# A change to a kernel

A Trainium2 kernel in raw Bass. Each change is traced through the code before it is run; then its result is given, and at the end why.

## The inputs

From the reference program:

~~~python
D_MODEL = 1024
BATCH = 1
SEQ = 256
DEPTH = 2
HEAD_DIM = 64
N_HEADS = D_MODEL // HEAD_DIM
N_KV_HEADS = 4
GROUP = N_HEADS // N_KV_HEADS
ROPE_THETA = 10000.0
RMS_EPS = 1e-6
NEG_INF = -1e30
POS_INF = 1e30
IDX_HEADS = 8
IDX_DIM = HEAD_DIM
DSA_TOPK = 256
DSA_Q_BLOCK = 128
CMP_LEN = 32
CMP_STRIDE = 16
CMP_HIDDEN = 256
SLC_LEN = 64
SLC_TOPN = 16
WINDOW = 512
NSA_Q_BLOCK = 64
N_NSA_BRANCH = 3
D_FF = 256 * ((8 * D_MODEL // 3 + 255) // 256)
N_EXPERTS = 8
TOP_K_EXPERTS = 2
D_FF_EXPERT = 7 * D_MODEL // 2
N_A_LAYERS = max(1, DEPTH // 2)
N_B_LAYERS = DEPTH - N_A_LAYERS
N_DENSE_LAYERS = (DEPTH + 1) // 2
N_MOE_LAYERS = DEPTH // 2
A_WIDTHS = (N_HEADS * HEAD_DIM, N_KV_HEADS * HEAD_DIM, N_KV_HEADS * HEAD_DIM, IDX_HEADS * IDX_DIM, IDX_DIM, IDX_HEADS)
A_IN = sum(A_WIDTHS)
B_IN = N_HEADS * HEAD_DIM + N_NSA_BRANCH * N_HEADS
KV_WIDTH = 2 * N_NSA_BRANCH * N_KV_HEADS * HEAD_DIM
F32 = jnp.float32
DEPTH_2 = 1
GRID_W = 64
CTX_LEN = 256
D_MIX = D_MODEL
def setup_inputs(seed=0):
    out = dict(first_inputs(seed))
    for name, value in second_inputs(seed + 1).items():
        if name != "x":
            out[name + "_2"] = value
    return out
def setup_inputs(seed=0):
    import zlib
    import numpy as np
    out = dict(_drawn_inputs(seed))
    spreads = {}
    factors = {'kv_gain': 3.488,
     'b_kv_ada': 8.0,
     'g_post_ffn_2': 4.748,
     'conv_b_2': 8.0,
     'mlstm_skip_2': 3.585,
     'b_router_group_2': 2.72,
     'b_router_expert_2': 8.0}
    for name, (base, spread) in spreads.items():
        noise = np.random.default_rng([zlib.crc32(name.encode()), seed]).standard_normal(out[name].shape)
        drawn = base * np.exp(spread * noise) if base else spread * noise
        out[name] = jnp.asarray(drawn.astype(out[name].dtype))
    for name, factor in factors.items():
        out[name] = (out[name] * factor).astype(out[name].dtype)
    return out
~~~

## The kernel

This version passes the check below. Parts that the changes do not touch are left out, as marked.

~~~python
import math
from contextlib import ExitStack
import numpy as np
import concourse.bass as bass
from concourse import mybir
F32 = mybir.dt.float32
I32 = mybir.dt.int32
ACT = mybir.ActivationFunctionType
ALU = mybir.AluOpType
AX = mybir.AxisListType.X
P = 128
D = 1024
KT = D // P
T = 256
NT = T // P
HD = 64
# ... lines 17 to 20 left out
NCMP = 15
D_FF = 2816
E1 = 8
F1 = 3584
E2 = 16
F2 = 512
# ... lines 27 to 32 left out
TAKEN = -3e38
SCALE = HD ** -0.5
NSLOT = 6
# ... lines 36 to 42 stand in the diff
    ("inv", 1), ("rank", E2), ("bwd", 1),
    ("before", P), ("iota", 96), ("part", 1), ("part64", 1),
    ("attn_gain", 2 * KT), ("ffn_gain", 2 * KT), ("kv_gain", KT), ("final_gain", KT),
    ("g_pre_mix", KT), ("g_post_mix", KT), ("g_pre_ffn", KT), ("g_post_ffn", KT),
    ("b_ada", 96), ("b_kv_ada", 16), ("b_ada_2", 48), ("c", KT), ("c2", KT * 2),
    ("router", KT * E1), ("router2", KT * 20), ("brouter2", 20), ("pe_k", 16), ("pe_v", 16),
# ... lines 49 to 54 stand in the diff
    for name, w in pack:
        off[name] = (n, w)
        n += w
# ... lines 58 to 60 left out
def program(nc, A, out):
    with ExitStack() as ctx:
        def sb(name, shape, dt=F32):
            return ctx.enter_context(nc.sbuf_tensor(name, shape, dt))
        def sem(name):
            return ctx.enter_context(nc.semaphore(name))
        def b3v(ap):
            return ap.rearrange("p (s n) -> p s n", s=2)
        ring = sb("ring", [P, NSLOT, SLOT])
        pack = sb("pack", [P, NPACK])
        posi = sb("posi", [P, T], I32)
# ... lines 72 to 85 left out
        tmp = sb("tmp", [P, 2, 512])
        cols = sb("cols", [P, 96])
        small = sb("small", [P, 12, 48])
        psum = ctx.enter_context(nc.psum_tensor("psum", [P, 8, 512], F32))
        def pk(name, *dims):
            o, w = OFF[name]
            ap = pack[:, o:o + w]
            if dims:
                ap = ap.rearrange(f"p (a b) -> p a b", a=dims[0])
            return ap
        def ar(o, n):
            return arena[:, o:o + n]
# ... lines 98 to 120 left out
        sg = ar(8192, 1024).rearrange("p (i a n) -> p i a n", i=2, a=2)
        hid = ar(9216, 1024).rearrange("p (i a n) -> p i a n", i=2, a=2)
# ... lines 123 to 146 left out
        flat = uT.rearrange("p a n -> p (a n)")
# ... lines 148 to 160 left out
        land = [sem(f"landed{i}") for i in range(NSLOT)]
        s_acc = sem("columns_weighted"); s_sums = sem("columns_summed")
        s_rsum = sem("row_sums"); s_rcopy = sem("row_sums_taken"); s_row = sem("modulation_row"); s_rowc = sem("modulation_row_taken")
        class Mix:
            def __init__(self, tag, E, F, N, nland, tab, few):
# ... lines 166 to 171 stand in the diff
                self.g, self.sg, self.u = sem(f"{tag}_gates_done"), sem(f"{tag}_silu_done"), sem(f"{tag}_ups_done")
                self.hid, self.dn = sem(f"{tag}_hidden_ready"), sem(f"{tag}_downs_done")
                self.s = sem(f"{tag}_scattered")
                self.yA, self.yV = sem(f"{tag}_rows_low"), sem(f"{tag}_rows_high")
                self.selg, self.v = sem(f"{tag}_scatter_ready"), sem(f"{tag}_vector_steps")
                self.slots = []
                self.land = [sem(f"{tag}_landed{i}") for i in range(nland)]
                self.tab = tab
                flat = uT.rearrange("p a n -> p (a n)")
                self.xg = flat[:, 0:KT * N].rearrange("p (k n) -> p k n", k=KT)
                self.silu = ar(8192, 8 * N).rearrange("p (i n) -> p i n", i=2)
                self.hidden = ar(8960, 8 * N).rearrange("p (i n) -> p i n", i=2)
                self.sums = ar(0, KT * N).rearrange("p (k n) -> p k n", k=KT)
# ... lines 185 to 193 stand in the diff
        vec = sem("vector_steps")
        consts = sem("consts_ready")
        s_cact = sem("c_activated")
# ... lines 197 to 213 left out
        s_a = sem("choices_ready"); s_tab = sem("tables_ready")
# ... lines 215 to 223 left out
        ident = pk("ident")
        stream, turn = [], list(range(NSLOT))
        landed = [0] * NSLOT
        place, freed = {}, {}
# ... lines 228 to 230 left out
        def add(name, src, a, b, rel=None, slot=None):
# ... lines 232 to 263 left out
        def add_ffn_in(c):
            f0, f1 = 512 * c, min(512 * c + 512, D_FF)
            end = -(-f1 // 256)
# ... lines 267 to 299 left out
        mix[0].slots = [next_slot() for _ in range(3)]
        HELD = next_slot()
        for n in range(2):
# ... lines 303 to 314 stand in the diff
            if n >= FIRST:
                freed[nm] = (s_acc, n + 1 - FIRST)
        jobs = []
        taken = {"A": 0, "V": 0}
        took_sem = {"A": act_took, "V": dve_took}
# ... lines 320 to 338 left out
        def bc(ap, a):
            return ap.rearrange("p (a n) -> p a n", a=1).to_broadcast([ap.shape[0], a, ap.shape[1]])
# ... lines 341 to 379 left out
        def _(pe):
            def chunk(name):
                slot, val, a, b = place[name]
                pe.wait_ge(land[slot], val)
# ... lines 384 to 451 left out
            def attention(kind, ks, vs, extra=None):
                units, base = att_units(kind), att_base[kind]
# ... lines 454 to 513 left out
            def ffn(names, half, ntot, X, base, ahead, between):
                def down(h):
                    dchunk = names[h // 2][2]
                    pe.wait_ge(s_hid, half + h + 1)
# ... lines 518 to 531 left out
                for h in range(ntot):
                    if h % 2 == 0:
                        ffn.g = names[h // 2][0]()
                    if half + h >= 2:
                        pe.wait_ge(s_sg, half + h - 1)
# ... lines 537 to 545 left out
                    if half + h >= 2:
                        pe.wait_ge(s_hid, half + h - 1)
# ... lines 548 to 571 left out
            def routing(m, X):
# ... lines 573 to 581 left out
                a, E = small[:, 0:2, 0:M.E], M.E
# ... lines 583 to 586 left out
                pe.matmul(b[:, 2 * E:3 * E], ones[:], a[:, 1, :], start=False, stop=True).then_inc(res, 1)
                settle()
                for bank, o in ((3, 46), (2, 54)):
                    if o == 54:
                        keep_busy(2, 0)
                        pe.wait_ge(s_lg, m + 1)
                    for q in range(4):
# ... lines 594 to 605 stand in the diff
            def first_mixture():
                M = mix[0]
                N, CH = M.N, M.CH
                wg, wu = (slot_view(M.slots[r], KT, 512) for r in range(2))
                wd = slot_view(M.slots[2], 4, D)
                def block(out, w, x, c0, **kw):
                    for hc in range(2):
# ... lines 613 to 619 left out
                pe.wait_ge(s_tab, 1)
                def tile(q, W):
                    pe.wait_ge(M.xgA, q + 1)
                    pe.wait_ge(M.xgV, q + 1)
# ... lines 624 to 626 left out
                    with pe.Fori(0, CH) as c:
                        n = q * CH + c
                        for k in range(KT):
                            if k % 4 == 0:
                                pe.wait_ge(M.land[k // 4], n * 16 + 16)
# ... lines 632 to 636 left out
                        for k in range(KT):
                            if k % 4 == 0:
                                pe.wait_ge(M.land[2 + k // 4], n * 16 + 16)
# ... lines 640 to 643 left out
                        pe.wait_ge(M.sg, n + 1)
# ... lines 645 to 649 left out
                        for f in range(4):
                            if f in (0, 3):
                                pe.wait_ge(M.hid, n * 2 + (1 if f == 0 else 2))
                            if f % 2 == 0:
                                pe.wait_ge(M.land[4 + f // 2], n * 16 + 16)
# ... lines 655 to 657 left out
                            if f % 2:
                                mm.then_inc(M.dn, 1)
# ... lines 660 to 665 left out
                    mm.then_inc(M.tr, 1)
# ... lines 667 to 675 left out
                last = pe.value_load(M.tab[0:1, TABLE:TABLE + 1], min_val=0, max_val=TABLE - 2)
                wide = pe.value_load(M.tab[0:1, TABLE + 1:TABLE + 2], min_val=1, max_val=TABLE - 2)
                with pe.Fori(0, wide) as q:
                    tile(q, N)
                with pe.Fori(wide, last + 1) as q:
                    tile(q, M.few)
# ... lines 682 to 690 stand in the diff
                            r, j = HD * half, k + KT // 2 * half
                            mm = pe.matmul(psum[:, 4 + j // 2, T * (j % 2):T * (j % 2) + T],
                                           rows_by_slot[r:r + HD, P * k:P * k + P], M.selG[r:r + HD, :], start=False,
                                           stop=False, skip_group_check=True)
                    mm.then_inc(M.s, 1)
                pe.wait_ge(M.sel, 1)
                pe.wait_ge(*mark["byt"][-1])
                gather(M)
# ... lines 699 to 739 stand in the diff
                pe.wait_ge(M.yV, done)
                pe.wait_ge(M.selg, done)
# ... lines 742 to 1018 left out
            def head_scores(j):
                both, one = key_blocks(j)
# ... lines 1021 to 1032 left out
            def head_sums(j):
                both, one = key_blocks(j)
# ... lines 1035 to 1078 left out
            for n in range(2):
                w = chunk(f"out2.{n}")
                for i in range(2):
# ... lines 1082 to 1086 left out
                    for m, (jj, k) in enumerate(steps):
                        if first and k < 4:
                            pe.wait_ge(s_m, k + 1)
                        X = sq[:, k, :] if k < 4 else uf[:, k - 4, :]
                        mm = pe.matmul(b[:, T * jj:T * jj + T], w[:, k, 256 * i + P * jj:256 * i + P * jj + P], X,
                                       start=(m == 0 if first else k == 0), stop=(k == (3 if first else KT - 1)),
                                       skip_group_check=True)
# ... lines 1094 to 1122 left out
        def _(act):
# ... lines 1124 to 1138 left out
            def activate_c():
                act.wait_ge(s_pack, 16)
                co = OFF["c"][0]
                act.activation(cact[:], pack[:, co:co + 3 * KT], ACT.Silu).then_inc(s_cact, 1)
            def h_pairs(v):
                return lambda i: (s_hT, 4 * v - 3 + i)
            def shift(dst, s, signal=None):
# ... lines 1146 to 1149 left out
                if signal is not None:
                    act.wait_ge(s_shift, shift.n)
                    act.sem_inc(signal, 1)
            shift.n = 0
            def raws(r, rows=P, n=2):
# ... lines 1155 to 1160 left out
                act.activation(raw[0:rows, r % 2, 0:n, :], b[0:rows, 0:n, :], ACT.Copy).then_inc(act_took, 1)
# ... lines 1162 to 1168 left out
            def attention(kind):
                units, base, heads = att_units(kind), att_base[kind], {"dsa": 0, "nsa": 4}[kind]
                n = len(units)
                def exponentials(u):
                    L = units[u][3]
                    x = expo[u % 3].rearrange("p (j n) -> p j n", j=4)
                    act.wait_ge(s_scored, base + u + 1)
# ... lines 1176 to 1180 left out
                def turned_copy(u):
                    L = units[u][3]
                    nk, w = -(-L // P), min(P, L)
                    act.wait_ge(s_turn, base + u + 1)
                    act.activation(expoT[u % 2][0:w, 0:4 * P * nk].rearrange("p (a n) -> p a n", a=nk), turned(w, nk),
                                   ACT.Copy).then_inc(s_turned, 1)
                def row_copy(c):
                    r = 32 * (c % 3)
                    act.wait_ge(s_row, c + 1)
                    act.activation(mod_rows[c // 3][r:r + 2, :], psum[r:r + 2, 0, :], ACT.Copy).then_inc(s_rowc, 1)
                def heads_copy(g):
                    act.wait_ge(s_oT, heads + g + 1)
                    act.activation(oT[:, 2 * g:2 * g + 2, :], b3(psum[:, 1 + g, :], 2), ACT.Copy).then_inc(s_otook, 1)
# ... lines 1194 to 1203 left out
            def silu(half, n):
                for h in range(n):
                    act.wait_ge(s_g, half + h + 1)
                    if half + h >= 2:
                        act.wait_ge(s_hid, half + h - 1)
                    act.activation(sg[:, h % 2], b3(psum[:, h % 2, :], 2), ACT.Silu).then_inc(s_sg, 1)
            def top(n):
                act.wait_ge(s_top, n)
                act.activation(small[:, 5:7, 0:1], small[:, 5:7, 0:1], ACT.Exp).then_inc(s_e, 1)
            def routing(m):
# ... lines 1214 to 1222 left out
                for i in range(4):
                    ins = act.activation(b3(psum[:, 4 + i, :], 4), bc(zeros[:], 4), ACT.Copy)
                ins.then_inc(s_zero, 1)
                for i, (bank, dst) in enumerate(((3, wrow), (2, grow))):
# ... lines 1227 to 1233 stand in the diff
            def clear_low():
                act.activation(b3(psum[:, 2, :], 4), bc(zeros[:], 4), ACT.Copy).then_inc(mix[0].clA, 1)
            def first_mixture():
                M = mix[0]
                N, CH = M.N, M.CH
# ... lines 1239 to 1242 left out
                act.wait_ge(s_tab, 1)
                last = act.value_load(M.tab[0:1, TABLE:TABLE + 1], min_val=0, max_val=TABLE - 2)
                with act.Fori(0, last + 1) as q:
                    with act.Fori(0, CH) as c:
                        n = q * CH + c
                        act.wait_ge(M.g, n * 2 + 2)
                        act.activation(M.silu[:, 0, :], psum[:, 0, 0:4 * N], ACT.Silu).then_inc(M.sg, 1)
                    act.wait_ge(M.dn, q * (2 * CH) + 2 * CH)
                    act.activation(M.sums[:, 0:4, :], psum[:, 2, 0:4 * N].rearrange("p (k n) -> p k n", k=4),
                                   ACT.Copy).then_inc(M.ytA, 1)
                    act.wait_ge(M.gath, q + 2)
                    inputs(M)
                    act.wait_ge(M.tr, q + 1)
# ... lines 1256 to 1258 left out
            def second_mixture():
                M = mix[1]
                act.sem_inc(M.yA, 1)
# ... lines 1262 to 1271 stand in the diff
                    by_slot(M)
                return last + 2
            act.dma_start(posi[:], A["positions"][0:1, :].to_broadcast([P, T])).then_inc(s_pos, 16)
            norm(hT, h_pairs(1))
            for p in range(FIRST // 2):
                copy_job("mrow", tmp[:, p, :], lambda b: b)
# ... lines 1278 to 1304 left out
            for q, (r, m) in enumerate(rounds()):
                act.wait_ge(s_rsum, q + 1)
                act.activation(sum_rows[r][0:32 * m, :], psum[0:32 * m, 1 + q % 3, :], ACT.Copy).then_inc(s_rcopy, 1)
# ... lines 1308 to 1316 left out
            for n in range(2):
                b = next_job(act, "w1", "A")
                terms = cols[:, 88 + 2 * n:90 + 2 * n]
                act.activation(terms, b[:, 60:136:75], ACT.Copy).then_inc(s_pe, 1)
# ... lines 1321 to 1347 left out
            for i in range(2):
                act.wait_ge(s_xc, 2 * i + 2)
                act.activation(xm[:, 2 * i:2 * i + 2, 1, 1:1 + T], b3(psum[:, 6 + i, :], 2), ACT.Copy).then_inc(s_xctook, 1)
            for i in range(2):
                copy_job("xm", xm[:, 2 * i:2 * i + 2, 0, 1:1 + T], lambda b: b3(b, 2))
            for i in range(2):
                b = next_job(act, "z", "A")
                act.activation(zs[:, 2 * i:2 * i + 2, :], b3(b, 2), ACT.Silu).then_inc(act_took, 1)
# ... lines 1356 to 1380 left out
            for j in range(8):
                both, one = key_blocks(j)
# ... lines 1383 to 1420 left out
        def _(dve):
            count = {}
            def V(ins, s=None):
                s = s or vec
                count[s] = count.get(s, 0) + 1
                ins.then_inc(s, 1)
                dve.wait_ge(s, count[s])
# ... lines 1428 to 1430 left out
            tt, ts, stt = dve.tensor_tensor, dve.tensor_scalar, dve.scalar_tensor_tensor
# ... lines 1432 to 1483 left out
            def residual(gate, before=None):
                for i in range(4):
# ... lines 1486 to 1491 left out
                    dve.sem_inc(s_hT, 1)
# ... lines 1493 to 1500 left out
            def attention(kind, masks, gate=None):
                units, base = att_units(kind), att_base[kind]
                nbr = 3 if gate is not None else 1
                def scored(u):
                    g, t, br, L = units[u]
                    dve.wait_ge(s_qk, base + u + 1)
# ... lines 1507 to 1509 left out
                def combine(u):
                    g, t, br, L = units[u]
                    dve.wait_ge(s_pv, base + u + 1)
# ... lines 1513 to 1530 left out
                    if nbr == 1:
                        dve.sem_inc(s_o, 1)
# ... lines 1533 to 1539 left out
            def ffn_static(half, n):
                for h in range(n):
                    dve.wait_ge(s_sg, half + h + 1)
                    dve.wait_ge(s_u, half + h + 1)
                    if half + h >= 2:
                        dve.wait_ge(s_dn, half + h - 1)
# ... lines 1546 to 1553 left out
            def selection(M, step):
                iota = pk("iota")[:, 0:M.N]
                for t in range(NT):
                    ins = ts(M.pick[:, t, :], iota, cols[:, G1 + t:G1 + t + 1], None, ALU.is_equal)
                step(ins)
                for t in range(NT):
# ... lines 1560 to 1566 stand in the diff
                ts(slot_no, slot_no, float(M.N), None, ALU.add).then_inc(M.v, 1)
            def first_mixture(gate):
                M = mix[0]
                N, CH, STEPS = M.N, M.CH, 4
                dve.sem_inc(M.s, 1)
                dve.wait_ge(s_grt, 2)
                last = dve.value_load(M.tab[0:1, TABLE:TABLE + 1], min_val=0, max_val=TABLE - 2)
# ... lines 1574 to 1579 left out
                with dve.Fori(0, last + 1) as q:
# ... lines 1581 to 1591 left out
                    with dve.Fori(0, CH) as c:
                        n = q * CH + c
                        dve.wait_ge(M.sg, n + 1)
                        dve.wait_ge(M.ua, n + 1)
                        tt(M.hidden[:, 0, 0:3 * N], M.silu[:, 0, 0:3 * N], psum[:, 1, 0:3 * N], ALU.mult).then_inc(M.hid, 1)
                        dve.wait_ge(M.u, n * 2 + 2)
                        tt(M.hidden[:, 0, 3 * N:4 * N], M.silu[:, 0, 3 * N:4 * N], psum[:, 0, 4 * N:5 * N],
                           ALU.mult).then_inc(M.hid, 1)
                    dve.wait_ge(M.v, q * STEPS + STEPS)
                    dve.wait_ge(M.dn, q * (2 * CH) + 2 * CH)
# ... lines 1602 to 1604 left out
                    dve.wait_ge(M.tr, q + 1)
# ... lines 1606 to 1608 left out
                add_sums(gate, lambda i: dve.wait_ge(s_sumb, last * 3 + (i + 1)) if i < 3 else dve.wait_ge(M.s, last + 2))
            def second_mixture():
                M = mix[1]
                N, STEPS = M.N, 4
                S = 2 * N
                dve.wait_ge(s_grt, 4)
                V(dve.memset(M.selG[0:S, :], 0.0))
# ... lines 1616 to 1622 stand in the diff
                    k = [0]
                    def step(ins):
                        k[0] += 1
                        ins.then_inc(M.v, 1)
                        dve.wait_ge(M.v, q * STEPS + k[0])
                    dve.wait_ge(M.gath, q + 1)
# ... lines 1629 to 1636 stand in the diff
                    dve.wait_ge(M.v, q * STEPS + STEPS)
                    dve.wait_ge(M.gath, q + 2)
                    inputs(M)
                    dve.wait_ge(M.dn, q + 1)
                    dve.tensor_copy(rows_by_slot[N:2 * N, 0:512], psum[N:2 * N, 3, :]).then_inc(M.yV, 1)
                dve.wait_ge(M.s, last + 2)
            def add_sums(gate, bank_done):
                for j in range(KT):
# ... lines 1645 to 1648 left out
                    if j % 2:
                        V(ins)
                        dve.sem_inc(s_hT, 1)
                dve.sem_inc(s_y, 1)
# ... lines 1653 to 1660 left out
            def top2(m, lg, factor=None):
                M = mix[m]
                E, N = M.E, M.N
                shape = [P, NT, E]
                a, w, l2 = (small[:, o:o + 2, 0:E] for o in (0, 7, 9))
# ... lines 1666 to 1674 left out
                V(ts(p1, small[:, 5:7, 0:1], 1.0, None, ALU.add))
                V(dve.reciprocal(p1, p1))
                if factor is not None:
                    V(tt(p1, p1, factor, ALU.mult))
                V(tt(p2, p1, small[:, 5:7, 0:1], ALU.mult))
                b = next_job(dve, "rank", "V")
# ... lines 1681 to 1689 stand in the diff
                    V(dve.memset(tiles[:, E:E + 1], 0.0))
                    V(ts(base[:, 0:E], tiles[:, E:2 * E], -1.0, 1.0, ALU.mult, ALU.add))
                    V(tt(tiles[:, 0:E], tiles[:, 0:E], base[:, 0:E], ALU.mult))
# ... lines 1693 to 1699 stand in the diff
                    V(tt(l2[:, 0, :], l2[:, 0, :], tiles[:, E:2 * E], ALU.mult))
# ... lines 1701 to 1712 stand in the diff
                V(dve.tensor_reduce(table.rearrange("p (i a) -> p i a", a=1), past, AX, ALU.add))
                V(ts(table, table, float(rows - 1), None, ALU.min))
                if M.few:
                    V(ts(less, table, float(E), -float(E), ALU.is_ge, ALU.mult))
                    V(tt(table, table, less, ALU.add))
                    V(dve.tensor_copy(M.tab[:, TABLE + 1:TABLE + 2], incl[:, E - 1:E]))
# ... lines 1719 to 1731 left out
            dve.sem_inc(s_hT, 4)
# ... lines 1733 to 1739 left out
            dve.sem_inc(s_mod, 1)
# ... lines 1741 to 1759 left out
            dve.sem_inc(s_ang, 1)
# ... lines 1761 to 1982 left out
            def norm_residual(n, X, g):
                dve.wait_ge(*mark["ms"][n])
                V(dve.reciprocal(rstd[:], root[:]))
                dve.sem_inc(s_norm, 1)
                V(tt(xn[:], X[:], bc(rstd[:], KT), ALU.mult))
                for k in range(KT):
                    ins = stt(hT[:, k, :], xn[:, k, :], g[:, k:k + 1], hT[:, k, :], ALU.mult, ALU.add)
                    if k % 2:
                        V(ins)
                        dve.sem_inc(s_hT, 1)
# ... lines 1993 to 2020 left out
            for t in range(NT):
                for g in range(2):
                    stt(rows_out[:, t, 512 * g:512 * g + 512], psum[:, 2 * t + g, :], cols[:, t:t + 1],
                        rows_h[:, t, 512 * g:512 * g + 512], ALU.mult, ALU.add).then_inc(s_fin, 1)
        @block.gpsimd
        def _(pool):
            base = att_base["nsa"]
            for u, (g, t, br, L) in enumerate(att_units("nsa")):
# ... lines 2029 to 2031 left out
                o = rows_o[:, t, T * g:T * g + T]
                pool.wait_ge(s_pvread, base + u + 1)
# ... lines 2034 to 2039 stand in the diff
            def load(name, src=None, wait=True):
                slot, _, a, b = place[name]
                src = src if src is not None else SRC[name]
                if wait and occupant[slot] is not None:
                    sp.wait_ge(*freed[occupant[slot]])
                occupant[slot] = name
                sp.dma_start(ring[:, slot, 0:a * b].rearrange("p (a b) -> p a b", a=a), src).then_inc(land[slot], 16)
            SRC = dict(stream)
            names = [n for n, _ in stream]
            sp.dma_start(hT[:], A["x_t"][:, :, :]).then_inc(s_x, 16)
# ... lines 2050 to 2060 stand in the diff
                M = mix[0]
                return (M.g, M.u, M.dn)[i // 2], q * (2 * M.CH) + (2 * c + i % 2 + 1)
            M = mix[0]
            CH = M.CH
            for i in range(6):
                if i % 2 == 0:
                    sp.wait_ge(*freed[occupant[M.slots[i // 2]]])
# ... lines 2068 to 2070 left out
            sp.wait_ge(s_tab, 1)
            last = sp.value_load(M.tab[0:1, TABLE:TABLE + 1], min_val=0, max_val=TABLE - 2)
            with sp.Fori(0, last) as q:
                e = sp.value_load(M.tab[0:1, bass.ds(q, 1)], min_val=0, max_val=E1 - 1)
                for c in range(CH - 1):
                    for i in range(6):
                        sp.wait_ge(*granule_used(q, c, i))
                        granule(e, c + 1, i)
                e = sp.value_load(M.tab[0:1, bass.ds(q + 1, 1)], min_val=0, max_val=E1 - 1)
                for i in range(6):
                    sp.wait_ge(*granule_used(q, CH - 1, i))
                    granule(e, 0, i)
            e = sp.value_load(M.tab[0:1, bass.ds(last, 1)], min_val=0, max_val=E1 - 1)
            for c in range(CH - 1):
                for i in range(6):
                    sp.wait_ge(*granule_used(last, c, i))
                    granule(e, c + 1, i)
            for r in range(3):
                occupant[M.slots[r]] = f"first{r}"
                freed[f"first{r}"] = granule_used(last, CH - 1, 2 * r + 1)
# ... lines 2091 to 2098 stand in the diff
                    sp.wait_ge(s_m, 4)
                    sp.wait_ge(*mark["fT"][1])
# ... lines 2101 to 2111 stand in the diff
                sp.wait_ge(s_fin, i + 1)
                sp.dma_start(out[0].rearrange("(t p) n -> p t n", p=P)[:, t, 512 * g:512 * g + 512],
                             rows_out[:, t, 512 * g:512 * g + 512]).then_inc(s_out, 16)
            sp.wait_ge(s_out, 64)
def constants():
    C = {}
# ... lines 2118 to 2122 left out
    end = 16 * np.arange(NCMP)[None, None, :] + 31
# ... lines 2124 to 2130 left out
    C["iota"] = np.tile(np.arange(96), (P, 1))
# ... lines 2132 to 2211 left out
    A = {n: nc.dram_tensor(f"in_{n}", a.shape, mybir.dt.from_np(a.dtype), kind="ExternalInput").ap()
         for n, a in arrays.items()}
# ... lines 2214 to 2217 left out
~~~

## The check

Each version is built for the chip and then run in the instruction-level simulator with its race detector on. The run must end, and the outputs must be finite and agree with the reference within bounds. A version can fail by a data race, a semaphore race, a deadlock, NaN or inf, wrong values, a read of memory that it has not written, or a refusal by the build. The simulator fills memory that was never written with NaN and refuses most reads of bytes that still belong to an earlier tile.

## Change 1, to the kernel above

~~~diff
--- before.py
+++ after.py
@@ -36,7 +36,11 @@
 SLOT = 4096
 RR = (1, 2, 3, 4, 5)
 TABLE = 32
-assert E2 + 2 * T // 64 < TABLE
+LAST = 2 * TABLE + E2
+ROUND = 12582912.0
+FLOOR = 31 / 64
+SUB = 32
+assert E2 // 2 + 2 * T // SUB < TABLE
 PACK = [
     ("ident", 128),
     ("causal", NT * T), ("cmpneg", NT * NCMP), ("cmp01", NT * NCMP),
@@ -49,6 +53,7 @@
     ("w2k", 2 * P), ("w2v", 2 * HD), ("conv_w", 12), ("conv_b", 4), ("norm_w", 4), ("skip", 4),
     ("wblk", 3 * 4 * 4), ("wif", 12 * 2 * 8), ("bif", 2),
 ]
+WEIGHTS2 = ("w_gate_2", "w_up_2", "w_down_2")
 PACK2 = [("anticausal", NT * T), ("blkmask", 32), ("dftc", 2 * P), ("dftt", NT * T), ("dfts", NT * T), ("wfour", 4 * P)]
 def offsets(pack):
     off, n = {}, 0
@@ -166,6 +171,7 @@
                 self.E, self.N, self.CH = E, N, F // 512
                 self.halves = N == HD
                 self.few = few
+                self.gat, self.gbank = (256, (1, 0)) if N == HD else (0, (0, 1))
                 self.tiles_max = -(-T // N)
                 self.sel, self.gath = sem(f"{tag}_selection_ready"), sem(f"{tag}_gathered")
                 self.xgA, self.xgV = sem(f"{tag}_inputs_low"), sem(f"{tag}_inputs_high")
@@ -185,9 +191,11 @@
                 self.pick = score[:, 0:NT, 0:N]
                 self.selG = prob[:, 0, :]
                 self.ua = sem(f"{tag}_ups_of_three_done")
+                self.gB, self.uB = sem(f"{tag}_odd_gates_done"), sem(f"{tag}_odd_ups_done")
+                self.ht, self.odd = sem(f"{tag}_hidden_turned"), sem(f"{tag}_odd_slot_free")
                 self.clA, self.clV = sem(f"{tag}_cleared_low"), sem(f"{tag}_cleared_high")
                 self.ytA, self.ytV, self.tr = sem(f"{tag}_sums_low"), sem(f"{tag}_sums_high"), sem(f"{tag}_transposed")
-        mix = [Mix("m1", E1, F1, 96, 6, posi[:, 0:64], 80), Mix("m2", E2, F2, 64, 3, posi[:, 64:128], 0)]
+        mix = [Mix("m1", E1, F1, 96, 6, posi[:, 0:64], 80), Mix("m2", E2, F2, 64, 6, posi[:, 64:192], 0)]
         by_token = sq.rearrange("p a n -> p (a n)").rearrange("p (t n) -> p t n", t=NT)
         res = sem("results")
         act_took = sem("act_took"); dve_took = sem("dve_took")
@@ -303,12 +311,12 @@
             add_cols(f"win2.{n}", A["w_in_2"], 512 * n, 512 * n + 512)
         held = ring[:, HELD, :]
         act2 = held[:, 0:2048].rearrange("p (a n) -> p a n", a=4)
-        rows_h, rows_out = (ring[:, mix[0].slots[i], 0:2048].rearrange("p (t n) -> p t n", t=NT) for i in (1, 2))
+        rows_h, rows_out = (ar(o, 2048).rearrange("p (t n) -> p t n", t=NT) for o in (11296, 3072))
         AFTER_MOE1 = len(stream)
         add_cols("win2.2", A["w_in_2"], 1024, 1536)
         for n in range(2):
             add_cols(f"out2.{n}", A["w_out_2"], 512 * n, 512 * n + 512)
-        mix[1].slots = turn[0:3]
+        mix[1].slots = list(turn)
         def slot_view(slot, a, b):
             return ring[:, slot, 0:a * b].rearrange("p (a b) -> p a b", a=a)
         for n, nm in enumerate([f"ada0.{c}" for c in range(12)] + [f"{n}.{c}" for n, _, c in ada_rest]):
@@ -594,12 +602,15 @@
                         mm = pe.matmul(psum[:, bank, P * q:P * q + P], cols[:, o + q:o + q + 1].to_broadcast([P, P]), ident,
                                        start=True, stop=True)
                     mm.then_inc(s_gr, 1)
-            def gather(M):
+            def gather(M, before_high=None):
                 N = M.N
                 for k in range(KT):
+                    if k == 4 and before_high:
+                        before_high()
                     for t in range(NT):
                         for hc in range(2):
-                            mm = pe.matmul(psum[HD * hc:HD * hc + HD, k // 4, N * (k % 4):N * (k % 4) + N],
+                            o = M.gat + N * (k % 4)
+                            mm = pe.matmul(psum[HD * hc:HD * hc + HD, M.gbank[k // 4], o:o + N],
                                            by_token[:, t, P * k + HD * hc:P * k + HD * hc + HD], M.pick[:, t, :],
                                            start=(t == 0), stop=(t == NT - 1), skip_group_check=True)
                 mm.then_inc(M.gath, 1)
@@ -682,9 +693,14 @@
             def second_mixture():
                 M = mix[1]
                 N = M.N
-                def chunk_of(q, r):
-                    pe.wait_ge(M.land[r], q * 16 + 16)
-                    return slot_view(M.slots[r], *((KT, 512) if r < 2 else (4, D)))
+                w = [slot_view(M.slots[3 * s + r], *((KT, 512) if r < 2 else (4, D))) for s in range(2) for r in range(3)]
+                def inward(s, r):
+                    for k in range(KT):
+                        for f in range(4):
+                            mm = pe.matmul(psum[SUB * f:SUB * f + SUB, r, P * s:P * s + P], M.xg[:, k, SUB * s:SUB * s + SUB],
+                                           w[3 * s + r][:, k, P * f:P * f + P], start=(k == 0), stop=(k == KT - 1),
+                                           skip_group_check=True)
+                    return mm
                 def scatter():
                     for k in range(KT // 2):
                         for half in range(2):
@@ -699,41 +715,40 @@
                 pe.wait_ge(s_zero, 2)
                 pe.wait_ge(s_grt, 4)
                 pe.wait_ge(s_tab, 2)
-                last = pe.value_load(M.tab[0:1, TABLE:TABLE + 1], min_val=0, max_val=TABLE - 2)
+                last = pe.value_load(M.tab[0:1, LAST:LAST + 1], min_val=0, max_val=TABLE - 2)
                 with pe.Fori(0, last + 1) as q:
-                    w = chunk_of(q, 0)
+                    even = pe.value_load(M.tab[0:1, bass.ds(q * 2, 1)], min_val=16, max_val=8 * E2)
+                    odd = pe.value_load(M.tab[0:1, bass.ds(q * 2 + 1, 1)], min_val=16, max_val=8 * E2)
                     pe.wait_ge(M.xgA, q + 1)
                     pe.wait_ge(M.xgV, q + 1)
-                    for f in range(4):
-                        for k in range(KT):
-                            for hc in range(2):
-                                o = P * f + HD * hc
-                                mm = pe.matmul(psum[HD * hc:HD * hc + HD, 0, N * f:N * f + N], w[:, k, o:o + HD],
-                                               M.xg[:, k, :], start=(k == 0), stop=(k == KT - 1),
-                                               skip_group_check=True)
-                    mm.then_inc(M.g, 1)
-                    w = chunk_of(q, 1)
-                    for f in range(4):
-                        for k in range(KT):
-                            for hc in range(2):
-                                o = P * f + HD * hc
-                                mm = pe.matmul(psum[HD * hc:HD * hc + HD, 1, N * f:N * f + N], w[:, k, o:o + HD],
-                                               M.xg[:, k, :], start=(k == 0), stop=(k == KT - 1),
-                                               skip_group_check=True)
-                    mm.then_inc(M.u, 1)
+                    pe.wait_ge(M.land[0], even)
+                    inward(0, 0).then_inc(M.g, 1)
+                    pe.wait_ge(M.land[3], odd)
+                    inward(1, 0).then_inc(M.gB, 1)
+                    pe.wait_ge(M.land[1], even)
+                    inward(0, 1).then_inc(M.u, 1)
+                    pe.wait_ge(M.land[4], odd)
+                    inward(1, 1).then_inc(M.uB, 1)
                     pe.wait_ge(M.yA, q + 1)
                     pe.wait_ge(M.yV, q + 1)
                     pe.wait_ge(M.selg, q + 1)
                     scatter()
+                    pe.wait_ge(M.hid, q + 1)
+                    for s in range(2):
+                        mm = pe.transpose(psum[:, 0, P * s:P * s + P], M.hidden[:, 0, P * s:P * s + P], ident)
+                    mm.then_inc(M.tr, 1)
                     pe.wait_ge(M.sel, q + 2)
-                    pe.wait_ge(M.hid, q + 1)
-                    gather(M)
-                    w = chunk_of(q, 2)
+                    gather(M, lambda: pe.wait_ge(M.ht, q + 1))
+                    pe.wait_ge(M.land[2], even)
+                    pe.wait_ge(M.land[5], odd)
                     for f in range(4):
                         for half in range(2):
-                            mm = pe.matmul(psum[HD * half:HD * half + HD, 2 + half, :], M.hidden[:, 0, N * f:N * f + N],
-                                           w[:, f, 512 * half:512 * half + 512], start=(f == 0), stop=(f == 3),
-                                           skip_group_check=True)
+                            for s in range(2):
+                                r = HD * half + SUB * s
+                                mm = pe.matmul(psum[r:r + SUB, 2 + half, :],
+                                               M.hidden[:, 1, P * s + SUB * f:P * s + SUB * f + SUB],
+                                               w[3 * s + 2][:, f, 512 * half:512 * half + 512], start=(f == 0), stop=(f == 3),
+                                               skip_group_check=True)
                     mm.then_inc(M.dn, 1)
                 done = last + 2
                 pe.wait_ge(M.yA, done)
@@ -1227,7 +1242,7 @@
                     act.wait_ge(s_gr, 2 * m + i + 1)
                     act.activation(dst, psum[:, bank, :], ACT.Copy).then_inc(s_grt, 1)
             def inputs(M):
-                act.activation(M.xg[:, 0:4, :], psum[:, 0, 0:4 * M.N].rearrange("p (k n) -> p k n", k=4),
+                act.activation(M.xg[:, 0:4, :], psum[:, M.gbank[0], M.gat:M.gat + 4 * M.N].rearrange("p (k n) -> p k n", k=4),
                                ACT.Copy).then_inc(M.xgA, 1)
             def by_slot(M):
                 act.activation(rows_by_slot[0:M.N, 0:512], psum[0:M.N, 2, :], ACT.Copy).then_inc(M.yA, 1)
@@ -1262,10 +1277,12 @@
                 act.wait_ge(M.gath, 1)
                 inputs(M)
                 act.wait_ge(s_tab, 2)
-                last = act.value_load(M.tab[0:1, TABLE:TABLE + 1], min_val=0, max_val=TABLE - 2)
+                last = act.value_load(M.tab[0:1, LAST:LAST + 1], min_val=0, max_val=TABLE - 2)
                 with act.Fori(0, last + 1) as q:
-                    act.wait_ge(M.g, q + 1)
-                    act.activation(M.silu[:, 0, :], psum[:, 0, 0:4 * M.N], ACT.Silu).then_inc(M.sg, 1)
+                    act.wait_ge(M.gB, q + 1)
+                    act.activation(M.silu[:, 0, :], psum[:, 0, 0:2 * P], ACT.Silu).then_inc(M.sg, 1)
+                    act.wait_ge(M.tr, q + 1)
+                    act.activation(M.hidden[:, 1, :], psum[:, 0, 0:2 * P], ACT.Copy).then_inc(M.ht, 1)
                     act.wait_ge(M.gath, q + 2)
                     inputs(M)
                     act.wait_ge(M.dn, q + 1)
@@ -1560,7 +1577,7 @@
                     ins = stt(M.pick[:, t, :], iota, cols[:, G2 + t:G2 + t + 1], M.pick[:, t, :], ALU.is_equal, ALU.add)
                 ins.then_inc(M.sel, 1)
             def inputs(M):
-                dve.tensor_copy(M.xg[:, 4:8, :], psum[:, 1, 0:4 * M.N].rearrange("p (k n) -> p k n", k=4)).then_inc(M.xgV, 1)
+                dve.tensor_copy(M.xg[:, 4:8, :], psum[:, M.gbank[1], M.gat:M.gat + 4 * M.N].rearrange("p (k n) -> p k n", k=4)).then_inc(M.xgV, 1)
             def weights_by_slot(M, S, step):
                 step(stt(tmp[0:S, 0, :], grow[0:S], slot_no[0:S], wrow[0:S], ALU.is_equal, ALU.mult))
                 tt(M.selG[0:S, :], tmp[0:S, 0, 0:T], tmp[0:S, 0, T:2 * T], ALU.add).then_inc(M.selg, 1)
@@ -1616,7 +1633,7 @@
                 V(dve.memset(rows_by_slot[0:S, :], 0.0))
                 dve.sem_inc(M.selg, 1)
                 dve.sem_inc(M.yV, 1)
-                last = dve.value_load(M.tab[0:1, TABLE:TABLE + 1], min_val=0, max_val=TABLE - 2)
+                last = dve.value_load(M.tab[0:1, LAST:LAST + 1], min_val=0, max_val=TABLE - 2)
                 dve.wait_ge(M.gath, 1)
                 inputs(M)
                 with dve.Fori(0, last + 1) as q:
@@ -1629,8 +1646,8 @@
                     step(ts(cols[:, G1:G1 + 4], cols[:, G1:G1 + 4], -float(N), None, ALU.add))
                     selection(M, step)
                     dve.wait_ge(M.sg, q + 1)
-                    dve.wait_ge(M.u, q + 1)
-                    tt(M.hidden[:, 0, :], M.silu[:, 0, :], psum[:, 1, 0:4 * N], ALU.mult).then_inc(M.hid, 1)
+                    dve.wait_ge(M.uB, q + 1)
+                    tt(M.hidden[:, 0, :], M.silu[:, 0, :], psum[:, 1, 0:2 * P], ALU.mult).then_inc(M.hid, 1)
                     dve.wait_ge(M.s, q + 1)
                     weights_by_slot(M, S, step)
                     assert k[0] == STEPS - 1
@@ -1681,9 +1698,17 @@
                 rkc = small[:, 7:10, 16:16 + E]
                 V(ts(rkc, b[:, 0:3 * E].rearrange("p (a n) -> p a n", a=3), float(D), None, ALU.mult), dve_took)
                 cnt, tiles, incl, base = rkc[:, 2, :], small[:, 4, 0:E], small[:, 4, 16:16 + E], small[:, 4, 32:32 + E]
-                V(ts(tiles, cnt, float(N), 1.0, ALU.is_gt, ALU.add))
-                for j in range(2, M.tiles_max):
-                    V(stt(tiles, cnt, float(N * j), tiles, ALU.is_gt, ALU.add))
+                if m == 0:
+                    V(ts(tiles, cnt, float(N), 1.0, ALU.is_gt, ALU.add))
+                    for j in range(2, M.tiles_max):
+                        V(stt(tiles, cnt, float(N * j), tiles, ALU.is_gt, ALU.add))
+                else:
+                    V(ts(tiles, cnt, 1 / SUB, -1 / SUB - FLOOR, ALU.mult, ALU.add))
+                    V(ts(tiles, tiles, ROUND, ROUND, ALU.add, ALU.subtract))
+                    V(ts(tiles, tiles, 1.0, 1.0, ALU.add, ALU.max))
+                    V(ts(l2, rkc[:, 0:2, :], 1 / SUB, -FLOOR, ALU.mult, ALU.add))
+                    V(ts(l2, l2, ROUND, ROUND, ALU.add, ALU.subtract))
+                    V(stt(rkc[:, 0:2, :], l2, float(SUB), rkc[:, 0:2, :], ALU.mult, ALU.add))
                 if M.few:
                     tiles, incl, base = small[:, 4, 0:2 * E], small[:, 4, 16:16 + 2 * E], small[:, 4, 32:32 + 2 * E]
                     V(ts(tiles[:, E:2 * E], cnt, float(M.few), None, ALU.is_le))
@@ -1693,7 +1718,11 @@
                 rows = tiles.shape[-1]
                 one = small[:, 6, 0:rows]
                 V(dve.memset(one, 1.0))
-                V(dve.tensor_tensor_scan(incl, one, tiles, 0.0, ALU.mult, ALU.add))
+                if m == 0:
+                    V(dve.tensor_tensor_scan(incl, one, tiles, 0.0, ALU.mult, ALU.add))
+                else:
+                    for a in range(2):
+                        V(dve.tensor_tensor_scan(incl[:, a::2], one[:, 0:E // 2], tiles[:, a::2], 0.0, ALU.mult, ALU.add))
                 V(tt(base, incl, tiles, ALU.subtract))
                 if M.few:
                     V(tt(l2[:, 0, :], base[:, E:2 * E], base[:, 0:E], ALU.subtract))
@@ -1701,12 +1730,28 @@
                     V(tt(base[:, 0:E], base[:, 0:E], l2[:, 0, :], ALU.add))
                     base = base[:, 0:E]
                 V(ts(base, base, float(N), None, ALU.mult))
+                if m:
+                    V(ts(base[:, 1::2], base[:, 1::2], float(SUB), None, ALU.add))
                 V(tt(rkc[:, 0:2, :], rkc[:, 0:2, :], bc(base, NT), ALU.add))
                 for i, oh in enumerate((oh1, oh2)):
                     V(tt(w, rkc[:, 0:2, :], oh, ALU.mult))
                     V(dve.tensor_reduce(cols3(54 + 2 * i), w, AX, ALU.add), s_lg if i else None)
                 V(dve.tensor_copy(slot_no, pk("part64" if m else "part")))
                 selection(M, V)
+                if m:
+                    flat = tmp.rearrange("p a n -> p (a n)")
+                    past, table, end = flat[:, 0:TABLE * E], flat[:, TABLE * E:TABLE * (E + 2)], small[:, 6, 16:17]
+                    V(tt(past.rearrange("p (i e) -> p i e", e=E),
+                         pk("iota")[:, 0:TABLE].rearrange("p (i a) -> p i a", a=1).to_broadcast([P, TABLE, E]), bc(incl, TABLE),
+                         ALU.is_ge))
+                    V(dve.tensor_reduce(table.rearrange("p (i a) -> p i a", a=2),
+                                        past.rearrange("p (i e a) -> p i a e", i=TABLE, a=2), AX, ALU.add))
+                    V(ts(table, table, float(E // 2 - 1), 16.0, ALU.min, ALU.mult))
+                    V(ts(M.tab[:, 0:2 * TABLE], table, 16.0, None, ALU.add))
+                    V(dve.tensor_copy(M.tab[:, 2 * TABLE:LAST], incl))
+                    V(tt(end, incl[:, E - 2:E - 1], incl[:, E - 1:E], ALU.max))
+                    V(ts(M.tab[:, LAST:LAST + 1], end, -1.0, None, ALU.add), s_tab)
+                    return
                 table, less, iota = small[:, 5, 16:48], small[:, 6, 16:48], pk("iota")[:, 0:TABLE]
                 past = tmp.rearrange("p a n -> p (a n)")[:, 0:TABLE * rows].rearrange("p (i e) -> p i e", e=rows)
                 V(tt(past, iota.rearrange("p (i a) -> p i a", a=1).to_broadcast([P, TABLE, rows]), bc(incl, TABLE), ALU.is_ge))
@@ -2034,6 +2079,20 @@
                 if br == 2:
                     pool.wait_ge(s_added, k)
                 pool.tensor_tensor(o, o, part_o[k % 2][:], ALU.add).then_inc(s_added, 1)
+            M = mix[1]
+            def expert(e, r):
+                pool.dma_start(ring[:, M.slots[3 + r], :], A[WEIGHTS2[r]][e]).then_inc(M.land[3 + r], 16)
+            for r, name in enumerate(("win2.2", "out2.0", "out2.1")):
+                assert place[name][0] == M.slots[3 + r]
+                pool.wait_ge(*freed[name])
+                expert(1, r)
+            pool.wait_ge(s_tab, 2)
+            for e in range(3, E2, 2):
+                tiles = pool.value_load(M.tab[0:1, 2 * TABLE + e - 2:2 * TABLE + e - 1], min_val=1, max_val=TABLE - 1)
+                for r in range(3):
+                    pool.wait_ge((M.gB, M.uB, M.dn)[r], tiles)
+                    pool.sem_inc(M.odd, 1)
+                    expert(e, r)
         @block.sync
         def _(sp):
             occupant = [None] * NSLOT
@@ -2050,11 +2109,11 @@
             sp.dma_start(pack[:], A["pack"][:, :]).then_inc(s_pack, 16)
             for n in names[:BEFORE_MOE1]:
                 load(n)
-            WEIGHTS = (("moe_w_gate", "moe_w_up", "moe_w_down"), ("w_gate_2", "w_up_2", "w_down_2"))
+            WEIGHTS = ("moe_w_gate", "moe_w_up", "moe_w_down")
             def granule(e, c, i):
                 M = mix[0]
                 r, j = i // 2, i % 2
-                w = A[WEIGHTS[0][r]][bass.ds(e, 1)][:, c, :, SLOT // 2 * j:SLOT // 2 * j + SLOT // 2]
+                w = A[WEIGHTS[r]][bass.ds(e, 1)][:, c, :, SLOT // 2 * j:SLOT // 2 * j + SLOT // 2]
                 dst = ring[:, M.slots[r], SLOT // 2 * j:SLOT // 2 * j + SLOT // 2]
                 sp.dma_start(dst, w.rearrange("e p n -> p (e n)")).then_inc(M.land[i], 16)
             def granule_used(q, c, i):
@@ -2091,8 +2150,7 @@
             for n in names[AFTER_MOE1:]:
                 load(n)
             def expert(e, r):
-                w = A[WEIGHTS[1][r]][bass.ds(e, 1)]
-                sp.dma_start(ring[:, mix[1].slots[r], :], w.rearrange("e p n -> p (e n)")).then_inc(mix[1].land[r], 16)
+                sp.dma_start(ring[:, mix[1].slots[r], :], A[WEIGHTS2[r]][e]).then_inc(mix[1].land[r], 16)
             M = mix[1]
             for r in (1, 2, 0):
                 if r == 0:
@@ -2101,11 +2159,10 @@
                 sp.wait_ge(*freed[occupant[M.slots[r]]])
                 expert(0, r)
             sp.wait_ge(s_tab, 2)
-            last = sp.value_load(M.tab[0:1, TABLE:TABLE + 1], min_val=0, max_val=TABLE - 2)
-            with sp.Fori(0, last) as q:
-                e = sp.value_load(M.tab[0:1, bass.ds(q + 1, 1)], min_val=0, max_val=E2 - 1)
+            for e in range(2, E2, 2):
+                tiles = sp.value_load(M.tab[0:1, 2 * TABLE + e - 2:2 * TABLE + e - 1], min_val=1, max_val=TABLE - 1)
                 for r in range(3):
-                    sp.wait_ge((M.g, M.u, M.dn)[r], q + 1)
+                    sp.wait_ge((M.g, M.u, M.dn)[r], tiles)
                     expert(e, r)
             for i in range(4):
                 t, g = i // 2, i % 2
~~~

### Trace

1. The diff in order.
   - Constants: `LAST`=80, `ROUND`, `FLOOR`, `SUB`=32, an assert and `WEIGHTS2`.
   - `Mix`: `gat`/`gbank`, new semaphores `gB`, `uB`, `ht`, `odd`; second mixture gets six `land` and `posi[:, 64:192]`.
   - `rows_h`/`rows_out` move to the arena at 11296 and 3072; `mix[1].slots = list(turn)`.
   - PE: `gather` moves to columns 256.. of banks (1, 0) for the second mixture; `second_mixture` runs an even and an odd expert per tile, 32 rows each, with a transpose.
   - ACT: new waits and a copy to `hidden[:, 1]`. DVE: waits on `uB`; `top2` builds parity tables.
   - Pool: loads odd experts. SP: loads even experts in a static loop.

2. Do the table sizes fit? The assert gives 8 + 512/32 = 24 < 32. `M.tab` has 128 columns and uses 0..80. `past` is 32·16 = 512 wide and `table` takes 512..575 of the 1024 columns of `tmp`. `end` is `small[:, 6, 16:17]`, beside `one` at 0:16. They fit.

3. Is the rounding a true floor? 12582912 is 1.5·2^23, so adding and subtracting rounds to an integer. For cnt = 32a+b+1 the argument is a + b/32 − 31/64, from a−0.484 to a+0.484, giving a; then +1. cnt=0 gives −0.516, so −1, then 0, then max 1. cnt=32 gives 1 and cnt=33 gives 2. Rank 33 becomes 33+32 = 65: tile 1, row 1. `base[:, 1::2]` gains 32, so odd experts own rows 32..63. The slots are right.

4. Does overwriting `l2` lose a one-hot still needed? `l2` sits in rows 9:11, columns 0:16; `rkc` has rows 7:10, columns 16:32, so they are disjoint. The first mixture overwrites `l2[:, 0, :]` before the `oh1`/`oh2` loop, so no one-hot is kept there; the definitions themselves are left out. `l2[:, 1, :]` is left to that inference.

5. Tables by hand. `incl[:, a::2]` is scanned per parity. `past` is (i, e) with expert index 2e'+a, and the rearrange to `p i a e` sums over e' only, so `table[2i+a]` counts finished experts of parity a. The result is min 7, ×16, +16: between 16 and 128, the declared limits 16 and `8 * E2`. If even counts are 5 and 40, incl is 1, 3: tile 0 waits for 16, tiles 1 and 2 for 32. When one parity ends early the index stays at 7, the weights stay in place, and no token owns those rows. Each step goes through `V`, and the last write alone signals `s_tab`.

6. Can a weight slot be overwritten while it is read? SP loads e=2 after `wait_ge(M.g, tiles)` with tiles = incl[0], that is, after all gates of expert 0; then `M.u` and `M.dn` likewise. Pool uses `gB`, `uB`, `dn` for its own slots. The first trip has expert(0) and expert(1) at 16; the middle trip reaches 16(j+1); the last is e=14 or 15 at 128. Each load is issued only after PE met the previous count and used the data, so two loads never share a `land` semaphore in flight. That matches the Trainium skill's DMA page, which wants the full 16 and one semaphore per in-flight buffer.

7. Slots 3..5: Pool waits `freed[name]` for `win2.2`, `out2.0`, `out2.1`, and asserts the same slots. The rows formerly in first-mixture slots have left for the arena. Who else uses arena 3072..5119 and 11296..13343 at the end is in lines left out; the printed second-mixture views there (0..511, 8192..8703, 8960..9471) do not overlap.

8. Do two accumulation groups collide in `inward`? For fixed s, four groups are open, at partitions 0, 32, 64, 96 of one bank. The Trainium skill's PSUM page says groups in different quadrants of one bank are independent. s=1 begins after s=0 closed; its `start` clears bits, not data. Operands: lhsT [128, 32], rhs [128, 128], output [32, 128]. Down uses partitions 0 and 32 of bank 2, 64 and 96 of bank 3: one group per quadrant.

9. Layout. PSUM row 32f+token holds feature P·f+column. The transpose gives column 128s+32f+token with the feature on partitions; down takes `P * s + SUB * f` with `w[:, f]`, and writes row 64·half+32·s. `by_slot` and the DVE copy read rows 0:64 of bank 2 and 64:128 of bank 3. The halves of the tile come back in slot order.

10. Is a bank shared by two engines? Gates fill bank 0; ACT waits `gB`, after both gates, and PE has moved to bank 1. DVE reads bank 1 after `uB`; PE then scatters to banks 4..7. The transpose into bank 0 waits `M.hid`, which follows `M.sg`. ACT copies bank 0 while PE gathers k=0..3 into bank 1; at k=4 `before_high` waits `M.ht`. Then ACT reads bank 1 and DVE bank 0 after `gath`, and the next `inward` waits `xgA` and `xgV`. Down touches banks 2 and 3 only, after `yA`/`yV`. The suspected collision at the high half of the gather is closed by `gather(M, lambda: pe.wait_ge(M.ht, q + 1))`.

11. The first gather has no `before_high`. It touches banks 0 and 1 as before, after the same `M.sel` and `mark["byt"]` waits; only the order of banks differs, and both waits precede either bank.

12. SBUF reuse. DVE rewrites `hidden[:, 0]` after `gath` q+2, which follows the transposes; the skill's TensorE page says matmuls complete in program order. ACT rewrites `hidden[:, 1]` after the next `tr`, behind the previous down. `silu` is rewritten after `tr`, hence after `hid`. `xg` is rewritten after `gath`, behind `inward`.

13. Do the waits form a cycle? For q=0 PE needs `xgA`/`xgV` 1 (initial `inputs`), land 16, then `yA`, `yV`, `selg` 1, all pre-incremented. Scatter gives `s`; DVE gives `sel` 2 and `hid` 1 without needing tile 0's transpose. ACT needs `tr` 1 and gives `ht` 1; PE finishes the gather and down. The middle trips shift by one. In the last, SP and Pool have nothing later to load, and PE's land waits stay at 128 or lower. `odd` is incremented and never waited on in print, so it cannot block.

14. Operands. GpSimd gets only DMA, waits and `value_load`, with no PSUM access. The strided slices have a printed relative, `b[:, 60:136:75]`. Output partition 96 is a legal column tile.

15. No fault was met in the printed lines. The riskiest access is the gather's high half into bank 0 while ACT reads the transposed hidden there, closed by the `M.ht` wait. What remains open is the arena placement of `rows_h` and `rows_out`, whose neighbours are left out. The forecast is a pass.

Verdict before the run: it passes the check (chance of passing: 75 in 100).

### Result

The version passed the check. It also gave the right result on a Trainium2 chip.

## Why change 1 passed

A near version failed with a data race:

~~~text
PsumBankConflict: PSUM bank conflict (core 0): Activation READ(psum) and the earlier PE WRITE(psum) both use PSUM bank 0, partitions 0-31, and nothing orders them: the earlier instruction is PE instruction #14121 and engine Activation is only synchronized with PE instructions through #14110.
Prior Instruction I-4277 :  PE Matmult out=[dt.float32@psum_set+384:[[4096, 64], [1, 64]]] in=[dt.float32@score_set+256:[[768, 128], [1, 64]], dt.float32@sq_set+1280:[[2048, 128], [1, 64]]] start_tensor_calc=False stop_tensor_calc=True tile_size=(128, 64) tile_position=(0, 0) 
[cut]
~~~

From that version to this one (the hunks that bear on the fault; 2 others are left out):

~~~diff
--- before.py
+++ after.py
@@ -172,5 +172,5 @@
                 self.halves = N == HD
                 self.few = few
-                self.gat = 256 if N == HD else 0
+                self.gat, self.gbank = (256, (1, 0)) if N == HD else (0, (0, 1))
                 self.tiles_max = -(-T // N)
                 self.sel, self.gath = sem(f"{tag}_selection_ready"), sem(f"{tag}_gathered")
@@ -603,11 +603,13 @@
                                        start=True, stop=True)
                     mm.then_inc(s_gr, 1)
-            def gather(M):
+            def gather(M, before_high=None):
                 N = M.N
                 for k in range(KT):
+                    if k == 4 and before_high:
+                        before_high()
                     for t in range(NT):
                         for hc in range(2):
                             o = M.gat + N * (k % 4)
-                            mm = pe.matmul(psum[HD * hc:HD * hc + HD, k // 4, o:o + N],
+                            mm = pe.matmul(psum[HD * hc:HD * hc + HD, M.gbank[k // 4], o:o + N],
                                            by_token[:, t, P * k + HD * hc:P * k + HD * hc + HD], M.pick[:, t, :],
                                            start=(t == 0), stop=(t == NT - 1), skip_group_check=True)
@@ -737,6 +739,5 @@
                     mm.then_inc(M.tr, 1)
                     pe.wait_ge(M.sel, q + 2)
-                    gather(M)
-                    pe.wait_ge(M.ht, q + 1)
+                    gather(M, lambda: pe.wait_ge(M.ht, q + 1))
                     pe.wait_ge(M.land[2], even)
                     pe.wait_ge(M.land[5], odd)
@@ -1242,5 +1243,5 @@
                     act.activation(dst, psum[:, bank, :], ACT.Copy).then_inc(s_grt, 1)
             def inputs(M):
-                act.activation(M.xg[:, 0:4, :], psum[:, 0, M.gat:M.gat + 4 * M.N].rearrange("p (k n) -> p k n", k=4),
+                act.activation(M.xg[:, 0:4, :], psum[:, M.gbank[0], M.gat:M.gat + 4 * M.N].rearrange("p (k n) -> p k n", k=4),
                                ACT.Copy).then_inc(M.xgA, 1)
             def by_slot(M):
@@ -1577,5 +1578,5 @@
                 ins.then_inc(M.sel, 1)
             def inputs(M):
-                dve.tensor_copy(M.xg[:, 4:8, :], psum[:, 1, M.gat:M.gat + 4 * M.N].rearrange("p (k n) -> p k n", k=4)).then_inc(M.xgV, 1)
+                dve.tensor_copy(M.xg[:, 4:8, :], psum[:, M.gbank[1], M.gat:M.gat + 4 * M.N].rearrange("p (k n) -> p k n", k=4)).then_inc(M.xgV, 1)
             def weights_by_slot(M, S, step):
                 step(stt(tmp[0:S, 0, :], grow[0:S], slot_no[0:S], wrow[0:S], ALU.is_equal, ALU.mult))
~~~

The easiest place to break was bank 0 after the transposes. PE writes the turned hidden block there, and ACT copies it out after `act.wait_ge(M.tr, q + 1)` while PE goes straight on to the gather.

In the near version the gather filled bank `k // 4`, so bank 0 came first, and `pe.wait_ge(M.ht, q + 1)` stood after the whole gather. The message names a PE write at `psum_set+384`. That is 256 + 64·2: k=2 in bank 0, and `start_tensor_calc=False` makes it t=1 and `tile_position=(0, 0)` makes it hc=0, the eleventh gather matmul. Eleven after #14110 is #14121, so #14110 is likely the second transpose, which signals `tr`, and the ACT read is likely the copy into `M.hidden[:, 1, :]`. Different columns gave no protection; the message's rule is the shared bank and partitions, and the PSUM skill page agrees.

Here `gbank` is (1, 0). The low half goes to bank 1, already released by `M.hid`, and `before_high` waits `M.ht` at k=4, before the gather's first write to bank 0. Both `inputs` read the swapped banks.

The added `pool.sem_inc(M.odd, 1)` is unrelated to this message; no run shows what it does.

The trace in hindsight. The forecast was right. Step 10 decided it: it traced both banks and closed the high half with the `M.ht` wait, the very line the near version had too late.

Step 11 is false in "only the order of banks differs": the columns also move, from 0..255 to 256..511. Step 14 is false in "GpSimd gets only DMA, waits and `value_load`": Pool also gets `pool.sem_inc(M.odd, 1)`. Neither changes the outcome.

Step 4 inferred from the first mixture that `l2` holds no live one-hot, and step 7 left the arena neighbours of `rows_h` and `rows_out` open; both rested on left-out lines. The pass settles both doubts for the checked input.

To carry over. When a PE block is moved into a PSUM bank that ACT or DVE is still reading, check that the wait for that reader stands before the first write to the bank, even where the columns are disjoint.
